# A change to a kernel

A Trainium2 kernel in Tile. Each change is traced through the code before it is run; then its result is given, and at the end why.

## The inputs

From the reference program:

~~~python
D_MODEL = 2048
BATCH = 1
SEQ = 512
DEPTH = 1
DEC_BATCH = 1
DEC_SEQ = 64
PAST_LEN = 1024
CHUNK = 64
MIX_WIDTH = D_MODEL
GLA_WIDTH = MIX_WIDTH // 2
GLA_HEADS = 4
GLA_DV = GLA_WIDTH // GLA_HEADS
GLA_DK = GLA_DV // 2
GLA_GATE_RANK = 16
GLA_GATE_NORM = 16.0
GDN_WIDTH = MIX_WIDTH - GLA_WIDTH
GDN_HEADS = 8
GDN_DV = GDN_WIDTH // GDN_HEADS
GDN_DK = 128
GDN_CONV = 4
GDN_CONV_DIM = 2 * GDN_HEADS * GDN_DK + GDN_WIDTH
D_FF = 5632
FFN_CONV = 3
N_MOD = 6
EPS = 1e-6
IN_SIZES = (GLA_HEADS * GLA_DK, GLA_HEADS * GLA_DK, GLA_WIDTH, GLA_WIDTH, GLA_GATE_RANK,
            GDN_HEADS * GDN_DK, GDN_HEADS * GDN_DK, GDN_WIDTH, GDN_WIDTH, GDN_HEADS, GDN_HEADS)
D_IN = sum(IN_SIZES)
IN_OFFSETS = tuple(int(v) for v in np.cumsum(IN_SIZES)[:-1])
kernel_name = 'hymba_gla_gdn_convglu_adaln_stream'
~~~

The reference program's inputs, by name, type and shape:

~~~text
x_prompt: float32 [1, 512, 2048]
x_sample: float32 [1, 64, 2048]
c_prompt: float32 [1, 2048]
c_sample: float32 [1, 2048]
state_gla: float32 [1, 1, 4, 128, 256]
state_gdn: float32 [1, 1, 8, 128, 128]
state_gdn_conv: float32 [1, 1, 3, 3072]
state_ffn_conv: float32 [1, 1, 2, 5632]
w_ada: float32 [1, 2048, 12288]
b_ada: float32 [1, 12288]
norm1: float32 [1, 2048]
w_in: float32 [1, 2048, 7200]
gla_wg: float32 [1, 16, 512]
gla_bg: float32 [1, 512]
gla_norm: float32 [1, 256]
gdn_conv_w: float32 [1, 4, 3072]
gdn_a_log: float32 [1, 8]
gdn_dt_bias: float32 [1, 8]
gdn_norm: float32 [1, 128]
w_out: float32 [1, 2048, 2048]
norm2: float32 [1, 2048]
w_up: float32 [1, 2048, 11264]
ffn_conv_w: float32 [1, 3, 5632]
ffn_conv_b: float32 [1, 5632]
w_down: float32 [1, 5632, 2048]
final_norm: float32 [2048]
~~~

## The kernel

This version passes the check below. Parts that the changes do not touch are left out, as marked.

~~~python
from contextlib import ExitStack, nullcontext
import numpy as np
import concourse.bass as bass
import concourse.tile as tile
from concourse import mybir
F32 = mybir.dt.float32
F32R = mybir.dt.float32r
I32 = mybir.dt.int32
AF = mybir.ActivationFunctionType
ALU = mybir.AluOpType
PSUM = bass.MemoryType.PSUM
DRAM = bass.MemoryType.DRAM
P = 128
D = 2048
KD = 16
TP, TS = 512, 64
HP, HS, HT = 256, 32, 288
NFF = 44
EPS = 1e-6
HZ, ZS = 290, 258
X_AT = (1, 2, 3, 4, 5)
AHEAD, JOB_AHEAD = 80, 80
JOB_RATE, ADA_RATE = 1.0, 0.72
TICK_US, HOP_US, DMA_US, ISSUE_US = 0.795, 0.25, 2.6, 0.5
ADA_BACKLOG, ADA_CREDIT = 1.0, 200.0
OP_US = {"V": (0.12, 1 / 960.0), "A": (0.10, 1 / 960.0), "G": (0.45, 1 / 400.0)}
ADA_AHEAD = 3
# ... lines 28 to 38 stand in the diff
B11, T1, T2, B21, T3, B22, T4 = range(7)
LEVELS = (1, 2, 4, 8, 16, 32, 64)
def _pair_mask(s):
    r = np.arange(P)
    same = (r[:, None] // (2 * s)) == (r[None, :] // (2 * s))
    m = same & ((r[:, None] // s) % 2 == 0)
    return m[:, (r // s) % 2 == 1].astype(np.float32)
def _shape_constants():
    r = np.arange(P)
    bd = (r[:, None] // 64) == (r[None, :] // 64)
    up = r[None, :] >= r[:, None]
    m = {"ident": np.eye(P)}
# ... lines 51 to 66 left out
    at, places = 0, {}
    for n in m:
        places[n] = (at, at + m[n].shape[1])
        at += m[n].shape[1]
    return places, np.concatenate(list(m.values()), 1).astype(np.float32)
CONST_AT, CONST_PACK = _shape_constants()
WAIT = "wait"
LONG = ("ident", "ones", "sel")
NARROW = ("tri", "tri2", "l127", "l63")
class Kern:
    def __init__(self, tc, ctx, i, o):
        self.tc, self.nc, self.ctx, self.i, self.o = tc, tc.nc, ctx, i, o
        self.n = 0
        self.cp = ctx.enter_context(tc.tile_pool(name="cp", bufs=1, side="left"))
# ... lines 81 to 87 left out
    def load_consts(self, pool, names):
        nc = self.nc
        a, b = CONST_AT[names[0]][0], CONST_AT[names[-1]][1]
        ct = pool.tile([P, b - a], F32, name=f"consts{a}") if pool else self.xr()[:, :b - a]
        nc.sync.dma_start(ct, self.i["consts"][:, a:b])
        for n in names:
            c0, c1 = CONST_AT[n]
            self.c[n] = ct[:, c0 - a:c1 - a]
    def name(self, s):
        self.n += 1
        return f"{s}_{self.n}"
# ... lines 99 to 106 left out
    def junk(self):
        if not self.scrap:
            self.scrap.append(self.kp.tile([P, P], F32, name="scrap"))
# ... lines 110 to 112 left out
    def rsqrt(self, out, src, n, parts=P):
        self.tv.tensor_scalar_add(out[:parts, :n], src[:parts, :n], EPS)
        self.pool.tensor_tensor(out[:parts, :n], out[:parts, :n], self.mhalf[:parts, :n], op=ALU.pow)
        self.slower("G", 0.7)
    def rsqrt_steps(self, out, src, n):
        self.rsqrt(out, src, n)
        yield from self.until()
    def transpose4(self, src4, n=4):
        ps = self.bank()
        for b in range(n):
            self.jt.transpose(ps[:, b * P:(b + 1) * P], src4[:, b], self.c["ident"])
        return ps[:, :n * P].rearrange("p (b t) -> p b t", b=n)
# ... lines 125 to 128 left out
    def gdn(self, qF, kF, x, gain, hcols, gb, s0, s_out, o_put, last_level):
        nc, c = self.nc, self.c
        V, A, T = self.jv, self.ja, self.jt
        pair = s0 is not None
# ... lines 133 to 153 left out
        for b in range(4):
            A.activation(junk, kps[:, b], AF.Square, accum_out=ss[:, b:b + 1])
            A.activation(kT[:, b], kps[:, b], AF.Copy, scale=wk[:, b:b + 1])
# ... lines 157 to 163 left out
        for b in range(4):
            A.activation(dl[:, b], dl[:, b], AF.Copy, scale=kt[:, 1, b:b + 1])
# ... lines 166 to 177 left out
        ps = self.bank().rearrange("p (b t) -> p b t", b=4)
        for b in range(4):
            T.matmul(ps[:, b], kF[:, b], kF[:, b], start=True, stop=True)
        V.tensor_tensor(a, ps, dl, op=ALU.mult)
        yield
        ps = self.bank().rearrange("p (b t) -> p b t", b=4)
        for b in range(4):
            T.matmul(ps[:, b], kF[:, b], qF[:, b], start=True, stop=True)
        V.tensor_tensor(du, ps, du, op=ALU.mult)
        V.tensor_tensor(qF, qF, gb, op=ALU.mult)
# ... lines 188 to 194 left out
        for s in (16, 32):
# ... lines 196 to 208 left out
            if s < last_level:
                A.activation(half(t, s, 0), half(self.transpose4(u), s, 0), AF.Copy)
# ... lines 211 to 225 left out
        for b in range(4):
            A.activation(vb[:, b], vps[:, b], AF.Copy, scale=kt[:, 0, b:b + 1])
# ... lines 228 to 230 left out
        for b in range(4):
            parts = [(0, P, st)] if not pair else [(0, 64, s0[2 * b]), (64, P, s0[2 * b + 1])]
            if parts[0][2] is not None:
                ps, r = self.bank(), self.half()
                for lo, hi, s_ in parts:
                    T.matmul(ps[lo:hi, :P], kF[:, b, lo:hi], s_, start=True, stop=True)
# ... lines 237 to 244 left out
            A.activation(w, ps[:, :P], AF.Copy)
            yield from self.hop()
            for n, (lo, hi, s_) in enumerate(parts):
                ps = self.bank()
                T.matmul(ps[:, :P], kT[lo:hi, b], w[lo:hi], start=True, stop=True)
                sn = self.sp.tile([P, P], F32, tag="st", bufs=3, name=self.name("st"))
                if s_ is None:
# ... lines 252 to 259 left out
            if parts[0][2] is None:
                T.matmul(ps[:, :P], du[:, b], w, start=True, stop=True)
            else:
                T.matmul(ps[:, :P], du[:, b], w, start=True, stop=False)
                for lo, hi, s_ in parts:
                    T.matmul(ps[lo:hi, :P], qF[:, b, lo:hi], s_, start=False, stop=True)
            A.activation(ops[:, b], ps[:, :P], AF.Copy, scale=rq[:, b:b + 1])
# ... lines 267 to 279 left out
        A.activation(kF, fps, AF.Copy, scale=gain)
# ... lines 281 to 285 left out
    def charge(self, key, n, extra=0.0):
        base, per = OP_US[key]
# ... lines 288 to 300 left out
        while name not in x or self.now < x[name, "at"]:
# ... lines 302 to 307 left out
        end, self.chain = self.chain + HOP_US, old
# ... lines 309 to 321 left out
    def inverse16(self, a, work):
# ... lines 323 to 331 left out
        xx, xt = [lane[:, n].rearrange("p (i j) -> p i j", i=16) for n in range(2)]
# ... lines 333 to 338 left out
        for i in range(1, 15):
            rest = slice(i + 1, 16)
            sh = [32, 15 - i, i]
            G.tensor_tensor(xt[:, rest, :i], xx[:, rest, i:i + 1].to_broadcast(sh), xx[:, i:i + 1, :i].to_broadcast(sh), op=ALU.mult)
            G.tensor_tensor(xx[:, rest, :i], xx[:, rest, :i], xt[:, rest, :i], op=ALU.add)
            yield WAIT
        G.tensor_copy(xt, xx.rearrange("p i j -> p j i"))
# ... lines 346 to 356 left out
        for w, x in enumerate((t, u)):
# ... lines 358 to 361 left out
    def gla(self, nb, qF, kF, g, x, s0, s_out, o_put):
        nc, c = self.nc, self.c
        V, A, T = self.jv, self.ja, self.jt
        pair = s0 is not None
# ... lines 366 to 370 left out
        ps = self.bank()[:, :w].rearrange("p (b t) -> p b t", b=nb)
        for b in range(nb):
            T.matmul(ps[:, b], kF[:, b], qF[:, b], start=True, stop=True)
        V.tensor_tensor(at, ps, self.bc4(c["ident"], nb), op=ALU.mult)
        yield
        for s in LEVELS:
# ... lines 377 to 383 left out
            V.tensor_tensor(ev[:, :, 0], ref, gv[:, :, 0], op=ALU.subtract)
            V.tensor_tensor(ev[:, :, 1], gv[:, :, 1], ref, op=ALU.subtract)
# ... lines 386 to 405 left out
        V.tensor_tensor(qd, qd, qF, op=ALU.mult)
# ... lines 407 to 410 left out
        V.tensor_tensor(kd.rearrange("p (n s) -> p n s", s=seg),
                        gs[:, :, seg - 1:seg].to_broadcast([P, nseg, seg]), gs, op=ALU.subtract)
# ... lines 413 to 416 left out
        V.tensor_tensor(kd3, kd3, kF, op=ALU.mult)
# ... lines 418 to 421 left out
        A.activation(kT, self.transpose4(kd3, nb), AF.Copy)
# ... lines 423 to 426 left out
        ons = [self.m()[:, :512].rearrange("p (b t) -> p b t", b=2) for _ in range(nb // 2)]
        st = None
        for b in range(nb):
# ... lines 430 to 432 left out
            first = parts[0][2] is None
            T.matmul(ops[:, b % 2], at[:, b], vT[b], start=True, stop=first)
            if not first:
                for lo, hi, s_ in parts:
                    T.matmul(ops[lo:hi, b % 2], qd[:, b, lo:hi], s_, start=False, stop=True)
            for n, (lo, hi, s_) in enumerate(parts):
                ps = self.bank()
                T.matmul(ps[:, :256], kT[lo:hi, b], vT[b][lo:hi], start=True, stop=True)
                sn = self.sp.tile([P, 256], F32, tag="sl", bufs=3, name=self.name("sl"))
                if s_ is None:
# ... lines 443 to 458 left out
        for f in range(2):
            ps = self.bank()
            for b in range(nb):
                T.transpose(ps[:, b * P:(b + 1) * P], ons[b // 2][:, b % 2, f * P:(f + 1) * P], c["ident"])
            A.activation((qd, kd3)[f], ps[:, :w].rearrange("p (b t) -> p b t", b=nb), AF.Copy, scale=self.vec("gla_norm", f))
# ... lines 464 to 472 left out
    def later(self, at, f):
        self.due.append((at, f))
    def run_due(self):
        while self.due and self.due[0][0] <= self.now:
            self.due.pop(0)[1]()
    def fewer(self, n):
        while sum(j[0].__name__ == "gdn" for j in self.jobs) > n:
            yield WAIT
    def start(self, gen, at=0.0):
        self.jobs.append([gen, max(at, self.now)])
    def spawn(self, gen):
        self.tasks.append([gen, self.now])
        self.run_tasks(self.tasks[-1:])
    def run_tasks(self, tasks):
        for j in tasks:
            self.chain = j[1]
            done = next(j[0], self) is self
            j[1], self.chain = self.chain, None
            if done:
                self.tasks.remove(j)
    def tick(self):
# ... lines 494 to 497 left out
        while self.at_job >= 1:
# ... lines 499 to 501 left out
        while self.at_ada >= 1 and self.free["V"] - self.now < ADA_BACKLOG:
            r = next(self.ada, self)
            if r is self or r is WAIT:
                break
            self.at_ada -= 1
    def job_step(self):
        for j in list(self.jobs):
            self.chain = j[1]
            r = next(j[0], self)
            j[1], self.chain = self.chain, None
            if r is self:
                self.jobs.remove(j)
            if r is not WAIT:
                return
    def drain(self):
        while self.jobs or self.tasks:
# ... lines 518 to 521 left out
    def mm6(self, ps, wh, wl, act, start, stop, halves=((0, HT), (1, HT)), bank=None):
        T = self.nc.tensor
        ah, al = act
        for x, f in ((ah, start), (al, False)):
            for h, n in halves:
                T.matmul(ps[:, h if bank is None else bank, :n], wh, x[:, h, :n], start=f, stop=False)
        for h, n in halves:
            T.matmul(ps[:, h if bank is None else bank, :n], wl, ah[:, h, :n], start=False, stop=stop)
    def gemm(self, ps, src, acts, order=None, tick=lambda: None):
        n, i = len(acts), 0
        for k0 in order or range(0, n, 8):
            k1 = min(n, k0 + 8)
            wh, wl = self.wtile(src(k0, k1))
            for k in range(k0, k1):
                self.mm6(ps, wh[:, k - k0], wl[:, k - k0], acts[k], i == 0, i == n - 1)
# ... lines 537 to 540 left out
    def split_mod(self, x, s, b, hh, hl, tmp, other=False):
        nc = self.nc
        for c, q in ((slice(0, HP), 0), (slice(HP, HT), 1)):
# ... lines 544 to 547 left out
        nc.scalar.activation(hh, tmp, AF.Copy)
        nc.vector.tensor_tensor(hl, tmp, hh.bitcast(F32), op=ALU.subtract)
    def htiles(self, k, w=HT):
        hh = self.hp.tile([P, 2, w], F32R, tag=f"hh{k}", name=self.name("hh"))
        hl = self.hp.tile([P, 2, w], F32R, tag=f"hl{k}", name=self.name("hl"))
        return hh, hl
    def hslot(self, tag, shape):
        return self.hp.tile(shape, F32, tag=tag, name=self.name("hs"))
    def load_vectors(self):
        nc, i = self.nc, self.i
        rows = lambda a: a.rearrange("(n p) -> n p", p=P)
        rows2 = lambda a: a.rearrange("i (n p) -> i n p", p=P).rearrange("i n p -> (i n) p")
        groups = [
            [("c0", rows(i["c_prompt"][0]), 16), ("c1", rows(i["c_sample"][0]), 16)],
            [("b_ada", rows(i["b_ada"][0]), 96), ("norm1", rows(i["norm1"][0]), 16), ("norm2", rows(i["norm2"][0]), 16)],
            [("gdn_conv_w", rows2(i["gdn_conv_w"][0]), 96), ("gla_bg", rows(i["gla_bg"][0]), 4),
             ("gla_norm", rows(i["gla_norm"][0]), 2), ("gdn_norm", rows(i["gdn_norm"][0]), 1)],
            [("ffn_conv_w", rows2(i["ffn_conv_w"][0][0:2]), 88)],
            [("ffn_conv_w2", rows2(i["ffn_conv_w"][0][2:3]), 44), ("ffn_conv_b", rows(i["ffn_conv_b"][0]), 44)],
            [("st_conv", rows2(i["state_gdn_conv"][0, 0]), 72)],
            [("st_ffn", rows2(i["state_ffn_conv"][0, 0]), 88)],
        ]
        cols = self.cp.tile([P, len(groups), P], F32, name="cols")
        self.vmap = {}
        places, rows_of = ("hh0", "hl0", "hh4", "hl4", "hl5", "hh4", "hl4"), {}
        def load(g):
            rt = self.hslot(places[g], [P, P])
            at = 0
            for name, ap, n in groups[g]:
                nc.sync.dma_start(rt[at:at + n], ap)
                self.vmap[name] = cols[:, g, at:at + n]
                at += n
            rows_of[g] = rt, at
        def turn(g):
            rt, at = rows_of.pop(g)
            ps = self.bank()
            nc.tensor.transpose(ps[:, :at], rt[:at], self.c["ident"][:at, :at])
            nc.vector.tensor_copy(cols[:, g, :at], ps[:, :at])
# ... lines 586 to 588 left out
    def raw(self):
        return self.wp.tile([P, 1024], F32, tag="raw", bufs=3, name=self.name("raw"))
    def raw_late(self):
        pool, tag = self.raws[self.n_raw % N_RAW]
        self.n_raw += 1
        return pool.tile([P, 1024], F32, tag=tag, name=self.name("raw"))
    def split(self, pool, src, tag, w, bufs, raw=None):
        nc = self.nc
        k, n = src.shape[1], src.shape[2]
        raw = raw or self.raw()
        hi = pool.tile([P, w], F32R, tag=tag + "h", bufs=bufs, name=self.name(tag + "h"))
        lo = pool.tile([P, w], F32R, tag=tag + "l", bufs=bufs, name=self.name(tag + "l"))
        n_ = k * n
        with self.tc.high_priority(offset=AHEAD):
            nc.sync.dma_start(raw[:, :n_].rearrange("p (k n) -> p k n", k=k), src)
            self.ta.activation(hi[:, :n_], raw[:, :n_], AF.Copy)
            self.tv.tensor_tensor(lo[:, :n_], raw[:, :n_], hi[:, :n_].bitcast(F32), op=ALU.subtract)
        return (hi[:, :n_].rearrange("p (k n) -> p k n", k=k), lo[:, :n_].rearrange("p (k n) -> p k n", k=k))
    def wtile(self, src, raw=None):
        return self.split(self.wq, src, "w", 1024, 3, raw)
    def head(self, pool):
        nc, i = self.nc, self.i
        V, A, T = nc.vector, nc.scalar, nc.tensor
# ... lines 612 to 618 stand in the diff
            for q in range(4):
                f = slice(q * 512, (q + 1) * 512)
                nc.sync.dma_start(xt[b][q][:n], i["x_prompt"][0, b * P:(b + 1) * P, f] if b < 4 else i["x_sample"][0, :, f])
        def x_square(b):
            n = P if b < 4 else TS
# ... lines 624 to 660 stand in the diff
        for s in range(2):
            A.activation(self.ct[:, s], self.vmap[f"c{s}"], AF.Silu)
            V.tensor_copy(cs[:, :, s], self.ct[:, s])
# ... lines 664 to 680 stand in the diff
                if k0 == 0:
# ... lines 682 to 729 stand in the diff
        def make(k):
            hh, hl = self.htiles(k)
# ... lines 732 to 757 stand in the diff
                    for j in range(2):
# ... lines 759 to 792 stand in the diff
        sc = Q_SCALE if name == "aq" else 1.0
        if g == 0:
# ... lines 795 to 804 stand in the diff
        self.nc.vector.tensor_tensor(
            self.mod[:, mi, k0:k0 + n], m,
            self.vec("b_ada", mi * KD + k0, n).unsqueeze(2).to_broadcast([P, n, 2]), op=ALU.add)
    def scale_mod(self, out, mi, norm, k0, n=4):
        self.nc.vector.scalar_tensor_tensor(
            out[:, k0:k0 + n], self.mod[:, mi, k0:k0 + n], 1.0,
            self.vec(norm, k0, n).unsqueeze(2).to_broadcast([P, n, 2]), op0=ALU.add, op1=ALU.mult)
    def ada_load(self, blk, k0, raw):
        w = raw().rearrange("p (k n) -> p k n", k=2)
        self.nc.sync.dma_start(w, self.i["w_ada"][0, k0 * P:(k0 + 2) * P, blk * 512:(blk + 1) * 512]
                               .rearrange("(k p) n -> p k n", p=P))
        return w
    def pause(self, at):
        while self.now < at:
            yield WAIT
    def ada_sum(self, blk, acc):
        T = self.nc.tensor
        ps = self.bank()
# ... lines 823 to 828 left out
        _, at = self.timed(self.ta.activation, rows, ps[:, :256], AF.Copy)
        yield from self.pause(at)
        pc = self.transpose4(rows.rearrange("p (b t) -> p b t", b=2), 2)
        for h in range(2):
            self.put_mod(blk // 4, 4 * (blk % 4) + 2 * h, pc.rearrange("p b (s c) -> p b s c", s=2)[:, :, :, 32 * h], 2)
    def ada_blocks(self, blocks, accs):
        V = self.tv
        todo = [(blk, k0) for blk in blocks for k0 in range(0, KD, 2)]
        got = []
        for n, (blk, k0) in enumerate(todo):
            while len(got) < min(len(todo), n + 1 + (1 if self.ending else ADA_AHEAD)):
                j = len(got)
                own = lambda: self.ap.tile([P, 1024], F32, tag="aw", bufs=2, name=self.name("aw"))
                got.append(self.ada_load(*todo[j], self.xr if j % 2 and not self.ending else own))
                if n == 0:
                    yield WAIT
            w = got[n]
            if k0 == 0:
                acc = [a() for a in accs]
            for k in range(2):
                for s in range(2):
                    col = self.ct[:, s, k0 + k:k0 + k + 1]
                    if k0 + k == 0:
                        V.tensor_scalar_mul(acc[s], w[:, k], col)
                    else:
                        V.scalar_tensor_tensor(acc[s], w[:, k], col, acc[s], op0=ALU.mult, op1=ALU.add)
                    yield
            if k0 + 2 == KD:
                yield from self.pause(self.free["V"] + HOP_US)
# ... lines 858 to 871 stand in the diff
        return s
    def mm_narrow(self, k, w):
        T = self.nc.tensor
        for n, x in enumerate(self.h[k]):
            for h in range(2):
                T.matmul(self.ps_nar[:NW, h, :HT], w, x[:, h], start=(k == 0 and n == 0), stop=(k == KD - 1 and n == 1))
    def narrow(self, pool):
        nc, i, c = self.nc, self.i, self.c
        V, A, T = nc.vector, nc.scalar, nc.tensor
        na = self.na = pool.tile([64, TP + TS], F32, name="na")
        V.tensor_copy(na[:, :TP].rearrange("p (h t) -> p h t", h=2), self.ps_nar[:64, :, :HP])
        V.tensor_copy(na[:, TP:].rearrange("p (h t) -> p h t", h=2), self.ps_nar[:64, :, HP:HT])
        self.load_consts(None, NARROW)
        g = lambda n, w=36: pool.tile([P, w], F32, name=n)
        ps = self.bank()
# ... lines 887 to 908 left out
        V.tensor_tensor(ar, ar, dt, op=ALU.add)
# ... lines 910 to 916 left out
        V.tensor_tensor(w, w, y, op=ALU.mult)
        V.tensor_tensor(ln, ln, w, op=ALU.mult)
        V.scalar_tensor_tensor(ln, ar, 0.0, ln, op0=ALU.max, op1=ALU.add)
        V.scalar_tensor_tensor(ln, ln, -1.0, al, op0=ALU.mult, op1=ALU.mult)
        ps = self.bank()
# ... lines 922 to 929 left out
        ps = self.bank()
        T.matmul(ps[:, :36], c["l127"], cum, start=True, stop=True)
        T.matmul(ps[:, 36:40], c["l63"], cum[:, 32:36], start=True, stop=True)
        last = g("last", 40)
        V.tensor_copy(last, ps[:, :40])
        self.g_egl, self.g_egs, self.g_wk, self.g_nbe = g("egl"), g("egs", 8), g("wk"), g("nbe")
        A.activation(self.g_egl, last[:, :36], AF.Exp)
        egs = self.g_egs.rearrange("p (j h) -> p j h", h=2)
        A.activation(egs[:, :, 0], last[:, 36:40], AF.Exp)
        A.activation(egs[:, :, 1], last[:, 32:36], AF.Exp)
        V.tensor_tensor(self.g_wk[:, :32], last[:, :32], cum[:, :32], op=ALU.subtract)
        V.tensor_tensor(self.g_wk[:64, 32:36], last[:64, 36:40], cum[:64, 32:36], op=ALU.subtract)
        V.tensor_tensor(self.g_wk[64:, 32:36], last[64:, 32:36], cum[64:, 32:36], op=ALU.subtract)
# ... lines 943 to 945 left out
        ps = self.bank()
        T.transpose(ps[:36, :P], cum, c["ident"])
# ... lines 948 to 954 left out
    def in_tile(self, off, order=None):
        ps = self.pgt()
        self.gemm(ps, self.w_in(off), self.h, order, tick=self.tick)
        return ps
    def put_s(self, name, col, write):
        t = self.sp.tile([P, TS], F32, tag="ts", bufs=4, name=self.name("ts"))
        write(t)
        (self.nc.sync if name == "ag" else self.nc.scalar).dma_start(self.sd[name][:, col * TS:(col + 1) * TS], t)
# ... lines 963 to 966 left out
    def gdn_conv(self, ps, t, dst, name, h, done):
        V, A = self.tv, self.ta
        cb = self.conv_in
        acc = self.ap.tile([P, 582], F32, tag="ca", bufs=1, name=self.name("ca"))
        A.activation(cb[:, 3:515].rearrange("p (h t) -> p h t", h=2), ps[:, :, :HP], AF.Copy)
        V.tensor_copy(cb[:, 518:582].rearrange("p (h t) -> p h t", h=2), ps[:, :, HP:HT])
        V.tensor_copy(cb[:, 515:518], self.vmap["st_conv"].rearrange("p (i t) -> p t i", i=3)[:, t])
        A.activation(acc[:, :579], cb[:, 0:579], AF.Copy, scale=self.vec("gdn_conv_w", t))
# ... lines 975 to 978 left out
        end = self.chain
        V.tensor_copy(self.cs[:, :, :, t], cb[:, 512:646].rearrange("p (s c) -> p s c", s=2)[:, :, 0:3])
        self.chain = end
        yield from self.until()
        A.activation(dst, acc[:, 0:512], AF.Silu)
        end = self.chain
        self.put_s(name, h, lambda s: A.activation(s, acc[:, 515:579], AF.Silu))
        done(end + HOP_US)
    def put_o(self, k, t):
        self.nc.sync.dma_start(self.od[k][:, :, :HP], t.rearrange("p b t -> p (b t)").rearrange("p (h t) -> p h t", h=2))
    def put_os(self, ks, t):
        for n, k in enumerate(ks):
            self.nc.sync.dma_start(self.od[k][:, :, HP:HT], t[:, n].rearrange("p (h t) -> p h t", h=2))
    def halves(self, ap):
        return ap.rearrange("p (h t) -> p h t", h=2)
    def gdn_heads(self):
# ... lines 995 to 997 left out
        def conv_tile(n, off, h, x):
            ps = self.ps_q0 if h == 0 and n == 0 else self.in_tile(off + h * P)
# ... lines 1000 to 1013 left out
        def vg(h, x):
# ... lines 1015 to 1017 left out
            _, at = self.timed(A.activation, self.halves(gt), ps[:, :, :HP], AF.Silu)
            self.put_s("g", h, lambda t: A.activation(self.halves(t), ps[:, :, HP:HT], AF.Silu))
# ... lines 1020 to 1023 left out
        for h in range(8):
            if h < 7:
                xs.append(qk(h + 1))
            vg(h, xs[h])
        self.start(self.gdn_samples())
        for s in range(2):
            ps = self.bank()
            nc.tensor.transpose(ps[:72, :P], self.cs[:, s].rearrange("p i t -> p (i t)"), self.c["ident"])
            rw = self.half()
            nc.vector.tensor_copy(rw[:72], ps[:72, :P])
            nc.sync.dma_start(o["ps"[s] + "_conv"][0, 0].rearrange("i (n p) -> i n p", p=P).rearrange("i n p -> (i n) p"), rw[:72])
# ... lines 1035 to 1064 left out
    def gla_gate(self, h, g, done):
        V, A, T = self.tv, self.ta, self.jt
        y, gss, ys = self.m(), self.half()[:, :TS], self.half()[:, :TS]
        one = self.c["ones"]
        parts = ((g, y, 0, TP, P), (gss, ys, TP, TS, TS))
        pss = [self.bank() for _ in parts]
        for ps, (z, t, c0, n, seg) in zip(pss, parts):
            T.matmul(ps[:, :n], self.wg[:, h * P:(h + 1) * P], self.na[:, c0:c0 + n], start=True, stop=True)
        for ps, (z, t, c0, n, seg) in zip(pss, parts):
            V.tensor_scalar_add(z, ps[:, :n], self.vec("gla_bg", h))
        yield from self.until()
        for z, t, c0, n, seg in parts:
            A.activation(t, z, AF.Abs)
        for z, t, c0, n, seg in parts:
            A.activation(t, t, AF.Exp, scale=-1.0)
        for z, t, c0, n, seg in parts:
# ... lines 1081 to 1083 left out
        for z, t, c0, n, seg in parts:
            V.scalar_tensor_tensor(t, z, 0.0, t, op0=ALU.min, op1=ALU.subtract)
            scan = lambda out, b: V.tensor_tensor_scan(out, one[:, :seg], t[:, b:b + seg], 0.0, op0=ALU.mult, op1=ALU.add)
            if n == TS:
# ... lines 1088 to 1091 left out
        done(self.chain + HOP_US)
    def gla_heads(self):
# ... lines 1094 to 1096 left out
        for h in range(4):
            self.ending = h == 3
            qk, x = [], {}
            for name, off, sc in (("aq", OFF_AQ, Q_SCALE), ("ak", OFF_AK, 1.0)):
                if (name, h) in self.early:
                    t = self.m("qkv")
                    self.nc.sync.dma_start(t, self.early[name, h])
                    qk.append(b4(t))
                    continue
                ps = self.in_tile(off + h * P)
                t = self.m("qkv")
                A.activation(self.halves(t), ps[:, :, :HP], AF.Copy, scale=sc)
                self.put_s(name, h, lambda t: A.activation(self.halves(t), ps[:, :, HP:HT], AF.Copy, scale=sc))
# ... lines 1110 to 1118 left out
            for f in range(2):
                ps = self.in_tile(OFF_AV + h * 256 + f * P)
                t = self.m("qkv")
                _, at = self.timed(A.activation, self.halves(t), ps[:, :, :HP], AF.Copy)
                self.put_s(f"av{f}", h, lambda t: A.activation(self.halves(t), ps[:, :, HP:HT], AF.Copy))
                def turn(t=t, f=f, vT=vT, x=x, h=h):
                    tp = self.transpose4(b4(t))
                    for b in range(2):
                        _, at = self.timed(A.activation, vT[b][:, :, f * P:(f + 1) * P], tp[:, 2 * b:2 * b + 2], AF.Copy)
# ... lines 1128 to 1132 left out
            for f in range(2):
                ps = self.in_tile(OFF_AR + h * 256 + f * P, (8, 0) if h == 3 and f == 1 else None)
                gt = self.m("gt")
                _, at = self.timed(A.activation, self.halves(gt), ps[:, :, :HP], AF.Silu)
# ... lines 1137 to 1144 left out
    def load_o(self, k, place):
        nc = self.nc
        raw = (self.xr, self.raw)[k % 2]()
        r = raw[:, :2 * HT].rearrange("p (h t) -> p h t", h=2)
        nc.sync.dma_start(r, self.od[k])
        hh, hl = place()
        nc.scalar.activation(hh, r, AF.Copy)
        nc.vector.tensor_tensor(hl, r, hh.bitcast(F32), op=ALU.subtract)
# ... lines 1153 to 1159 left out
        raw = self.xr()
# ... lines 1161 to 1164 left out
        ps = self.transpose4(raw[:, :512].rearrange("p (b t) -> p b t", b=4))
        nc.scalar.activation(t[:, :, :HP], ps.rearrange("p (h b) t -> p h (b t)", h=2), AF.Copy)
        ps = self.bank()
        nc.tensor.transpose(ps[:, :TS], raw[:TS, 512:512 + P], self.c["ident"][:TS, :TS])
# ... lines 1169 to 1172 left out
    def slot(self, place, dt, w=HZ):
        pool, tag = place
        return pool.tile([P, 2, w], dt, tag=tag, name=self.name("slot"))
# ... lines 1176 to 1193 left out
    def parts(self, j):
        lo, hi = self.x1[j], self.x1[j + NPAIR]
        return lo[:, 0], lo[:, 1], hi[:, 0], hi[:, 1]
    def put(self, c, j, src, place=None):
        place = place or self.places.pop(0)
        t = self.slot(place, F32R)
        self.split_z(t[:, 0], t[:, 1], src)
        self.combos[c, j] = t[:, 0], t[:, 1], place
    def split_z(self, hi, lo, src):
        self.nc.scalar.activation(hi, src, AF.Copy)
        self.nc.vector.tensor_tensor(lo, src, hi.bitcast(F32), op=ALU.subtract)
    def pair_early(self, j):
        V = self.nc.vector
        b11, b12, b21, b22 = self.parts(j)
        self.put(B11, j, b11)
        V.tensor_tensor(b11, b12, b11, op=ALU.subtract)
        self.put(T1, j, b11)
        t = self.xr()[:, :HZ]
        V.tensor_tensor(t, b22, b12, op=ALU.subtract)
        V.tensor_tensor(b12, b22, b11, op=ALU.subtract)
# ... lines 1214 to 1216 left out
        V.tensor_tensor(b21, b21, b12, op=ALU.subtract)
# ... lines 1218 to 1221 left out
        V = self.nc.vector
        b11, b12, b21, b22 = self.parts(j)
        self.put(B11, j, b11)
        V.tensor_tensor(b11, b12, b11, op=ALU.subtract)
        V.tensor_tensor(b12, b22, b12, op=ALU.subtract)
    def pair_late(self, c, j):
        V = self.nc.vector
# ... lines 1229 to 1250 left out
        V, A, T = nc.vector, nc.scalar, nc.tensor
        w = HZ // 5 * 2
        av = self.sq.rearrange("p h t -> p (h t)")
        ps = self.bank()
# ... lines 1255 to 1260 left out
        V.tensor_tensor(dg[:w], self.c["ident"][:w, :w].unsqueeze(1).to_broadcast([w, 5, w]),
                        rs[:w, :5].unsqueeze(2).to_broadcast([w, 5, w]), op=ALU.mult)
# ... lines 1263 to 1277 left out
    def up_split(self, src):
        hi, lo = [self.wq.tile([P, 1024], F32R, tag="w" + c, bufs=3, name=self.name("w" + c))
                  .rearrange("p (k n) -> p k n", k=NPAIR) for c in "hl"]
        self.nc.scalar.activation(hi, src, AF.Copy)
        self.nc.vector.tensor_tensor(lo, src, hi.bitcast(F32), op=ALU.subtract)
# ... lines 1283 to 1286 left out
    def up_first(self, t):
        s1 = self.a[t, "s1"] = self.up_s(1)
        self.nc.vector.tensor_tensor(s1, self.a[t, "a21"], self.a[t, "a22"], op=ALU.add)
    def up_prep(self, t, c):
        V, a = self.nc.vector, self.a
# ... lines 1292 to 1300 left out
                V.tensor_tensor(s2, g("s1"), g("a11"), op=ALU.subtract)
# ... lines 1302 to 1318 left out
    def up_product(self, t, c):
        if c == 0:
            self.banks = [self.bank()[:, :HZ] for _ in range(3)]
        T, (wh, wl) = self.nc.tensor, self.a.pop((t, "w", c))
        ps = self.banks[(0, 2, 1, 0, 1, 2, 1)[c]]
        for j in range(NPAIR):
            hi, lo, _ = self.combos[c, j]
# ... lines 1326 to 1330 left out
        V, A, G = nc.vector, nc.scalar, nc.gpsimd
# ... lines 1332 to 1366 left out
        V, A, cb = self.nc.vector, self.nc.scalar, self.cb
# ... lines 1368 to 1371 left out
        V = self.nc.vector
# ... lines 1373 to 1378 left out
    def up(self):
# ... lines 1380 to 1384 left out
        ahead = 2
# ... lines 1386 to 1406 left out
    def acts(self, g):
        nc, out = self.nc, []
        places = self.sets[g % 2]
        for n in range(4):
            raw, hh, hl = [self.slot(places[3 * n + i], (F32, F32R, F32R)[i], HT) for i in range(3)]
# ... lines 1412 to 1416 left out
    def down(self):
# ... lines 1418 to 1421 left out
        self.raw = self.raw_late
        places = take(KD)
# ... lines 1424 to 1427 left out
        for g in range(NFF // 4 - 1):
            for m0 in range(0, KD, 2):
                wh, wl = self.wtile(self.w_down(4 * g, m0))
                if m0 == 6:
                    ahead = self.acts(g + 1)
# ... lines 1433 to 1443 left out
    def final(self, acts, free):
# ... lines 1445 to 1448 left out
        places = 2 * wide(12)
        late = []
# ... lines 1451 to 1467 left out
    def final_w(self, m):
        src = self.w_down(NFF - 4, m)
# ... lines 1470 to 1472 left out
        raw = self.raw().rearrange("p (k n) -> p k n", k=4)
# ... lines 1474 to 1482 left out
    def final_begin(self):
# ... lines 1484 to 1491 left out
        for s in range(2):
            ps = self.bank()
            nc.tensor.transpose(ps[:88, :P], self.fs[:, s].rearrange("p i t -> p (i t)"), self.c["ident"])
            rw = self.v_tile()[:, 0, :P]
# ... lines 1496 to 1499 left out
        V, A, T = nc.vector, nc.scalar, nc.tensor
        for c0, n, y, ms in blocks:
# ... lines 1502 to 1512 left out
        for c0, n, y, ms in blocks:
# ... lines 1514 to 1526 left out
def layer_kernel(tc, i, o):
    nc = tc.nc
    with ExitStack() as ctx:
        K = Kern(tc, ctx, i, o)
# ... lines 1531 to 1542 left out
        K.hp = pool(ctx, "hp", bufs=1)
        K.wq = pool(ctx, "wq", "right", bufs=3)
        with ExitStack() as early:
            K.wp = pool(early, "wp", "right", bufs=3)
            with ExitStack() as right:
# ... lines 1548 to 1554 left out
                K.cs = K.kp.tile([P, 2, 3, 24], F32, name="cs")
# ... lines 1556 to 1580 left out
            own, late = z[:N_EXTRA - 16], z[N_EXTRA - 16:]
# ... lines 1582 to 1629 left out
    def transpose(self, out, *a):
        self.k.charge_pe(0.11)
        return self.engine.transpose(out, *a)
    def matmul(self, out, *a, **kw):
        self.k.charge_pe(0.22 * max(1.0, _size(out) / P))
        return self.engine.matmul(out, *a, **kw)
class _InTurn:
    def __init__(self, tc, engine):
        self.tc, self.engine, self.last = tc, engine, None
# ... lines 1639 to 1663 left out
    def tile(self, shape, dt, tag, name):
        return self.p.tile(shape, dt, tag=tag, bufs=self.BUFS[tag], name=name)
# ... lines 1666 to 1689 left out
~~~

## The check

Each version is built for the chip and then run in the instruction-level simulator with its race detector on. The run must end, and the outputs must be finite and agree with the reference within bounds. A version can fail by a data race, a semaphore race, a deadlock, NaN or inf, wrong values, a read of memory that it has not written, or a refusal by the build. The simulator fills memory that was never written with NaN and refuses most reads of bytes that still belong to an earlier tile. Tile gives a tile its slot at its first write; tiles of one tag take their slots in the order in which the code first writes them, while other ready work may be reordered; a deadlock over slots is found when the kernel is built.

## Change 1, to the kernel above

~~~diff
--- before.py
+++ after.py
@@ -28,11 +28,12 @@
 LATE = 3
 N_EARLY = 4
 N_EXTRA = 24
-N_HRAW, HRAW_AHEAD = 8, 3
+N_HRAW, HRAW_AHEAD = 9, 3
 N_RAW = 6
 NW = 66
 OFF_AQ, OFF_AK, OFF_AV, OFF_AR, OFF_ALR = 0, 512, 1024, 2048, 3072
 OFF_BQ, OFF_BK, OFF_BV, OFF_BG, OFF_BB = 3088, 4112, 5136, 6160, 7184
+GROUPS = ((0, 2), (2, 3), (5, 4), (9, 4), (13, 3))
 EARLY = (("q", OFF_BQ, 0), ("aq", OFF_AQ, 0), ("ak", OFF_AK, 0), ("aq", OFF_AQ, 1), ("ak", OFF_AK, 1), ("aq", OFF_AQ, 2))
 Q_SCALE = float(P) ** -0.5
 NPAIR = KD // 2
@@ -612,7 +613,8 @@
         xT = pool.tile([P, KD, 2, HT], F32, tag="xT", bufs=1, name="xT")
         places = [f"h{c}{k}" for k in range(15, 4, -1) for c in "hl"]
         slot = lambda: self.hslot(places.pop(0), [P, 512])
-        xt, ms = {}, {}
+        xt, ms, squared = {}, {}, []
+        last = lambda: nc.cur_bb.bb.instructions[-1]
         def x_load(b):
             n = P if b < 4 else TS
             xt[b] = [slot() for _ in range(4)]
@@ -624,37 +626,44 @@
             ms[b] = pool.tile([P, 8], F32, tag="ms4", bufs=2, name=self.name("ms4"))
             for q in range(4):
                 A.activation(junk[:n], xt[b][q][:n], AF.Square, scale=float(D) ** -0.5, accum_out=ms[b][:n, q:q + 1])
-        def x_scale(b):
+                squared.append(last())
+        def x_norm(b):
             n, m = P if b < 4 else TS, ms[b]
             V.tensor_reduce(m[:n, 4:5], m[:n, 0:4], axis=mybir.AxisListType.X, op=ALU.add)
             self.rsqrt(m[:, 5:6], m[:, 4:5], 1, n)
+        def x_scale(b):
+            n, m = P if b < 4 else TS, ms[b]
             for q in range(4):
                 V.tensor_scalar_mul(xt[b][q][:n], xt[b][q][:n], m[:n, 5:6])
-        def x_turn(b):
+        def x_turn(b, middle):
             n = P if b < 4 else TS
             per = 4 if b < 4 else 8
             for k0 in range(0, KD, per):
                 ps = self.pgt()[:, 0]
                 for k in range(k0, k0 + per):
-                    T.transpose(ps[:, (k - k0) * n:(k - k0 + 1) * n], xt[b][k // 4][:n, k % 4 * P:(k % 4 + 1) * P],
-                                self.c["ident"][:n, :n])
+                    with self.tc.issue_after(summed[0]) if summed else nullcontext():
+                        T.transpose(ps[:, (k - k0) * n:(k - k0 + 1) * n], xt[b][k // 4][:n, k % 4 * P:(k % 4 + 1) * P],
+                                    self.c["ident"][:n, :n])
                 even = k0 // per % 2 == 0
                 put = (lambda o, x: A.activation(o, x, AF.Copy)) if even else V.tensor_copy
-                if b < 4:
-                    put(xT[:, k0:k0 + per, b // 2, (b % 2) * P:(b % 2 + 1) * P], ps.rearrange("p (k t) -> p k t", k=per))
-                else:
-                    for h in range(2):
-                        put(xT[:, k0:k0 + per, h, HP:HT], ps.rearrange("p (k h t) -> p k h t", k=per, h=2)[:, :, h])
+                ahead = 4 * b + (8 if k0 // per < 2 else 10)
+                with self.tc.issue_after(squared[min(len(squared), ahead) - 1]):
+                    if b < 4:
+                        put(xT[:, k0:k0 + per, b // 2, (b % 2) * P:(b % 2 + 1) * P], ps.rearrange("p (k t) -> p k t", k=per))
+                    else:
+                        for h in range(2):
+                            put(xT[:, k0:k0 + per, h, HP:HT], ps.rearrange("p (k h t) -> p k h t", k=per, h=2)[:, :, h])
+                if k0 // per == 1 and middle is not None:
+                    with self.tc.issue_after(last()):
+                        middle()
         junk = slot()
         x_load(0)
+        self.load_consts(self.cp, LONG)
         x_load(1)
-        self.load_consts(self.cp, LONG)
         v_load, v_turn = self.load_vectors()
         v_load(0)
-        v_load(1)
         x_load(2)
         v_turn(0)
-        v_turn(1)
         self.ct = self.cp.tile([P, 2, KD], F32, name="ct")
         cs = pool.tile([P, KD, 32], F32, tag="cs", bufs=1, name="cs")
         nc.gpsimd.memset(cs, 0.0)
@@ -664,17 +673,27 @@
         self.mod = self.cp.tile([P, 6, KD, 2], F32, name="mod")
         s1 = self.cp.tile([P, KD, 2], F32, name="s1")
         hraw = self.hraw = lambda: pool.tile([P, 1024], F32, tag="hraw", bufs=N_HRAW, name=self.name("hraw"))
-        todo = [(g, mi, k0) for g in range(4) for mi in (1, 0) for k0 in range(0, KD, 4)]
+        todo = [(g, mi, k0) for g in range(len(GROUPS)) for mi in (1, 0) for k0 in range(0, KD, 4)]
         got = {}
+        per_tile = lambda g: 4 if GROUPS[g][1] == 2 else 2
         def ada_ahead(n):
             for j in range(len(got), min(n, len(todo))):
                 g, mi, k0 = todo[j]
-                c0 = mi * D + g * 512
-                got[j] = [hraw().rearrange("p (k n) -> p k n", k=2) for _ in range(2)]
+                (m0, nm), per = GROUPS[g], per_tile(g)
+                c0, w = mi * D + m0 * P, nm * P
+                got[j] = [hraw()[:, :per * w].rearrange("p (k n) -> p k n", k=per) for _ in range(4 // per)]
                 for h, raw in enumerate(got[j]):
-                    k1 = k0 + 2 * h
-                    nc.sync.dma_start(raw, i["w_ada"][0, k1 * P:(k1 + 2) * P, c0:c0 + 512].rearrange("(k p) n -> p k n", p=P))
+                    k1 = k0 + per * h
+                    nc.sync.dma_start(raw, i["w_ada"][0, k1 * P:(k1 + per) * P, c0:c0 + w].rearrange("(k p) n -> p k n", p=P))
+        def ada_fill():
+            while len(got) < len(todo):
+                held = sum(len(x) for x in got.values() if x)
+                if held + 4 // per_tile(todo[len(got)][0]) > N_HRAW - 1:
+                    return
+                ada_ahead(len(got) + 1)
         def modulation(g):
+            (m0, nm), per = GROUPS[g], per_tile(g)
+            w = nm * P
             for n in range(8 * g, 8 * g + 8):
                 _, mi, k0 = todo[n]
                 ada_ahead(n + 1)
@@ -682,48 +701,58 @@
                     ps = self.bank()
                 for k in (2, 3, 0, 1):
                     with self.tc.issue_after(last) if k == 0 else nullcontext():
-                        T.matmul(ps[32 * k:32 * k + 32], cs[:, k0 + k], got[n][k // 2][:, k % 2], start=(k0 == 0), stop=(k0 == KD - 4))
+                        T.matmul(ps[32 * k:32 * k + 32, :w], cs[:, k0 + k], got[n][k // per][:, k % per], start=(k0 == 0), stop=(k0 == KD - 4))
                     last = nc.cur_bb.bb.instructions[-1]
+                summed[:] = [last]
                 got[n] = None
-                ada_ahead(n + 1 + HRAW_AHEAD)
+                ada_fill()
                 if k0 + 4 < KD:
                     yield
                     continue
                 rw = pool.tile([P, 512], F32, tag="rw", bufs=1, name=self.name("rw"))
-                V.tensor_copy(rw, ps)
+                V.tensor_copy(rw[:, :w], ps[:, :w])
                 if g > 0:
                     yield
-                pc = self.transpose4(rw.rearrange("p (b t) -> p b t", b=4))
-                m = pool.tile([P, 4, 2], F32, tag="msum", bufs=2, name=self.name("msum"))
+                pc = self.transpose4(rw[:, :w].rearrange("p (b t) -> p b t", b=nm), nm)
+                m = pool.tile([P, 4, 2], F32, tag="msum", bufs=2, name=self.name("msum"))[:, :nm]
                 V.tensor_reduce(m, pc.rearrange("p b (j q) -> p b q j", j=4)[:, :, 0:2], axis=mybir.AxisListType.X, op=ALU.add)
-                self.put_mod(mi, 4 * g, m)
+                self.put_mod(mi, m0, m, nm)
                 if mi == 1:
-                    self.scale_mod(s1, 1, "norm1", 4 * g)
-        first = modulation(0)
-        ada_ahead(1)
-        x_load(3)
-        ada_ahead(2)
-        x_load(4)
-        for g in (2, 3, 4):
-            v_load(g)
-        late = [lambda: v_turn(2), lambda: v_turn(3), lambda: v_load(5), lambda: v_turn(4), lambda: v_load(6), lambda: v_turn(5), lambda: v_turn(6)]
-        for b in range(5):
-            if b == 0:
-                x_square(0)
-            x_scale(b)
-            if b < 4:
-                x_square(b + 1)
-            x_turn(b)
-            if b > 0:
-                next(first)
-        for _ in first:
-            pass
-        pairs = [(g, e) for g in range(4) for e in range(0, len(EARLY), 2)]
+                    self.scale_mod(s1, 1, "norm1", m0, nm)
+        pairs = [(g, e) for g in range(len(GROUPS)) for e in range(0, len(EARLY), 2)]
         self.h, raws = [], {}
         def w_ahead(n):
             for j in range(len(raws), min(n, len(pairs))):
                 g, e = pairs[j]
-                raws[j] = self.pair_load([off + h * P for _, off, h in EARLY[e:e + 2]], 4 * g)
+                raws[j] = self.pair_load([off + h * P for _, off, h in EARLY[e:e + 2]], *GROUPS[g]), GROUPS[g][1]
+        first, summed = modulation(0), []
+        ada_ahead(2)
+        x_load(3)
+        x_load(4)
+        ada_ahead(4)
+        v_load(1)
+        ada_ahead(7)
+        w_ahead(1)
+        nar = self.narrow_load(*GROUPS[0])
+        x_square(0)
+        x_norm(0)
+        x_scale(0)
+        x_square(1)
+        for b in range(5):
+            if b < 4:
+                x_norm(b + 1)
+            if b < 3:
+                x_square(b + 2)
+            x_turn(b, (lambda b=b: x_scale(b + 1)) if b < 4 else None)
+            if b > 0:
+                next(first)
+            if b == 3:
+                v_turn(1)
+        for _ in first:
+            pass
+        nar = self.narrow_split(pool, nar)
+        late = [lambda: [v_load(g) for g in (2, 3, 4)], lambda: v_turn(2), lambda: v_turn(3), lambda: (v_turn(4), v_load(5), v_load(6)),
+                lambda: v_turn(5), lambda: v_turn(6)]
         w_ahead(2)
         ps_nar = self.ps_nar = self.pm.tile([P, 2, 512], F32, tag="nar", bufs=1, name="ps_nar")
         accs = [pool.tile([P, 2, HT], F32, tag=f"acc{e}", bufs=1, name=f"acc{e}") for e in range(len(EARLY))]
@@ -732,26 +761,32 @@
             tmp = pool.tile([P, 2, HT], F32, tag="tmp", bufs=2, name=self.name("tmp"))
             self.split_mod(xT[:, k], s1[:, k], self.mod[:, 0, k], hh, hl, tmp, k in (1, 3))
             self.h.append((hh, hl))
-        nar = self.narrow_w(pool, 0)
-        for g in range(4):
-            mods = modulation(g + 1) if g < 3 else iter(())
-            ks = range(4 * g, 4 * g + 4)
+        for g, (m0, nm) in enumerate(GROUPS):
+            ks = range(m0, m0 + nm)
+            end = g == len(GROUPS) - 1
+            mods = iter(()) if end else modulation(g + 1)
+            units = nm * len(EARLY)
+            done = stepped = 0
+            def product(e, j, k):
+                nonlocal done, stepped
+                self.mm6(ps[j], w[j][0][:, k - m0], w[j][1][:, k - m0], self.h[k], k == m0, k == ks[-1])
+                done += 1
+                while stepped < 10 and stepped * (units - nm) < 10 * done:
+                    next(mods, None)
+                    stepped += 1
             for e in range(0, len(EARLY), 2):
-                w = self.pair_split(raws[3 * g + e // 2])
+                w = self.pair_split(*raws[3 * g + e // 2])
                 ps = [self.pgt() for _ in range(2)]
                 if e == 0:
                     for k in ks:
                         if k == len(self.h):
                             make(k)
-                        self.mm_narrow(k, nar[:, k % 4])
+                        self.mm_narrow(k, nar[:, k - m0])
                         for j in range(2):
-                            self.mm6(ps[j], w[j][0][:, k % 4], w[j][1][:, k % 4], self.h[k], k == 4 * g, k == 4 * g + 3)
+                            product(e, j, k)
                         if k == ks[1]:
                             w_ahead(3 * g + 3)
-                        next(mods, None)
-                        if late:
-                            late.pop(0)()
-                    if g == 3:
+                    if end:
                         raw = self.xr()
                         self.ps_nar = raw[:, :2 * HT].rearrange("p (h t) -> p h t", h=2)
                         V.tensor_copy(self.ps_nar[:64], ps_nar[:64, :, :HT])
@@ -759,34 +794,31 @@
                         self.sum_early(j, g, ps[j], accs[j])
                     continue
                 for j in range(2):
-                    if e == 4 and g < 3 and j == 0:
-                        nar = self.narrow_w(pool, 4 * g + 4)
+                    if e == 4 and not end and j == 0:
+                        nar = self.narrow_split(pool, self.narrow_load(*GROUPS[g + 1]))
                     for k in ks:
-                        if e == 4 and g < 3 and j == 1 and k % 2 == 0:
-                            make(4 * g + 4 + k % 4 // 2)
-                        self.mm6(ps[j], w[j][0][:, k % 4], w[j][1][:, k % 4], self.h[k], k == 4 * g, k == 4 * g + 3)
-                        if k % 2 == 1:
-                            next(mods, None)
-                        if k == ks[1]:
-                            if late:
-                                late.pop(0)()
-                            if j == 0:
-                                w_ahead(3 * g + e // 2 + 3)
+                        if e == 4 and not end and j == 1 and k - m0 < 2:
+                            make(len(self.h))
+                        product(e, j, k)
+                        if g > 0 and e == 2 and late:
+                            late.pop(0)()
+                        if k == ks[1] and j == 0:
+                            w_ahead(3 * g + e // 2 + 3)
                     self.sum_early(e + j, g, ps[j], accs[e + j])
             for _ in mods:
                 pass
-    def pair_load(self, offs, k0):
-        raw = self.raw()
+    def pair_load(self, offs, k0, n):
+        raw, w = self.raw(), n * P
         for e, off in enumerate(offs):
-            self.nc.sync.dma_start(raw[:, e * 512:(e + 1) * 512].rearrange("p (k n) -> p k n", k=4), self.w_in(off)(k0, k0 + 4))
+            self.nc.sync.dma_start(raw[:, e * w:(e + 1) * w].rearrange("p (k n) -> p k n", k=n), self.w_in(off)(k0, k0 + n))
         return raw
-    def pair_split(self, raw):
-        nc = self.nc
-        hi, lo = [self.wq.tile([P, 1024], F32R, tag="w" + c, bufs=3, name=self.name("w" + c)) for c in "hl"]
+    def pair_split(self, raw, n):
+        nc, w = self.nc, n * P
+        hi, lo = [self.wq.tile([P, 1024], F32R, tag="w" + c, bufs=3, name=self.name("w" + c))[:, :2 * w] for c in "hl"]
         with self.tc.high_priority(offset=AHEAD):
-            nc.scalar.activation(hi, raw, AF.Copy)
-            nc.vector.tensor_tensor(lo, raw, hi.bitcast(F32), op=ALU.subtract)
-        return [[x[:, e * 512:(e + 1) * 512].rearrange("p (k n) -> p k n", k=4) for x in (hi, lo)] for e in range(2)]
+            nc.scalar.activation(hi, raw[:, :2 * w], AF.Copy)
+            nc.vector.tensor_tensor(lo, raw[:, :2 * w], hi.bitcast(F32), op=ALU.subtract)
+        return [[x[:, e * w:(e + 1) * w].rearrange("p (k n) -> p k n", k=n) for x in (hi, lo)] for e in range(2)]
     def sum_early(self, e, g, ps, acc):
         nc = self.nc
         name, _, h = EARLY[e]
@@ -795,10 +827,10 @@
             nc.scalar.activation(acc, ps[:, :, :HT], AF.Copy, scale=sc)
             return
         out = acc
-        if g == 3 and name == "q":
+        if g == len(GROUPS) - 1 and name == "q":
             out = self.ps_q0 = self.xr()[:, :2 * HT].rearrange("p (h t) -> p h t", h=2)
         nc.vector.scalar_tensor_tensor(out, ps[:, :, :HT], sc, acc, op0=ALU.mult, op1=ALU.add)
-        if g == 3 and name != "q":
+        if g == len(GROUPS) - 1 and name != "q":
             nc.sync.dma_start(self.halves(self.early[name, h]), acc[:, :, :HP])
             nc.sync.dma_start(self.halves(self.sd[name][:, h * TS:(h + 1) * TS]), acc[:, :, HP:])
     def put_mod(self, mi, k0, m, n=4):
@@ -858,14 +890,16 @@
                 yield from self.ada_sum(blk, acc)
     def w_in(self, off):
         return lambda k0, k1: self.i["w_in"][0, k0 * P:k1 * P, off:off + P].rearrange("(k p) n -> p k n", p=P)
-    def narrow_w(self, pool, k0):
-        nc = self.nc
+    def narrow_load(self, k0, n):
         raw = self.hraw()
-        s = pool.tile([P, 4, NW], F32R, tag="nar", bufs=2, name=self.name("nar"))
-        r = raw[:, :128].rearrange("p (k n) -> p k n", k=4)
+        r = raw[:, :32 * n].rearrange("p (k n) -> p k n", k=n)
         for c, off in ((0, OFF_ALR), (16, OFF_BB)):
-            nc.sync.dma_start(r[:, :, c:c + 16], self.i["w_in"][0, k0 * P:(k0 + 4) * P, off:off + 16]
-                              .rearrange("(k p) n -> p k n", p=P))
+            self.nc.sync.dma_start(r[:, :, c:c + 16], self.i["w_in"][0, k0 * P:(k0 + n) * P, off:off + 16]
+                                   .rearrange("(k p) n -> p k n", p=P))
+        return r, n
+    def narrow_split(self, pool, src):
+        nc, (r, n) = self.nc, src
+        s = pool.tile([P, 4, NW], F32R, tag="nar", bufs=2, name=self.name("nar"))[:, :n]
         nc.gpsimd.memset(s.bitcast(F32), 0.0)
         nc.scalar.activation(s[:, :, 0:32], r, AF.Copy)
         nc.vector.tensor_tensor(s[:, :, 32:64], r, s[:, :, 0:32].bitcast(F32), op=ALU.subtract)
~~~

### Trace

1. Hunks in order:
 - Constants: `N_HRAW` 8→9; new `GROUPS = ((0, 2), (2, 3), (5, 4), (9, 4), (13, 3))`.
 - `head`, x part: `squared`, `last`, `x_norm` split from `x_scale`; `x_turn(b, middle)` with `issue_after` on PE, ACT and V (tag `ms4`, pgt banks, `xT`).
 - Vector loads: `v_load(1)`/`v_turn(1)` move later.
 - `ada_ahead`, new `ada_fill`, `modulation` (tag `hraw`, `bank()`, `rw`, `msum`) take widths `nm * P`.
 - Start-up order: `w_ahead(1)`, narrow load, x loop; `late` is rewritten.
 - Product loop over `GROUPS`: `product` steps `mods`; `make` and `late.pop` move (tags `hh{k}`, `hl{k}`, `nar`, `raw`).
 - `pair_load`, `pair_split`, `narrow_load`, `narrow_split` take the group size; `sum_early` tests `g == len(GROUPS) - 1`.

2. New names. `last` is a lambda in `head`; inside `modulation`, `last = nc.cur_bb...` makes a separate local, set at k=2 before its use at k=0. `summed` and `squared` are lists bound in `head` before `x_turn` or the generator runs, and `summed[:] = [last]` mutates without rebinding. `nonlocal done, stepped` finds `done = stepped = 0` in `head`. No name is read before it is bound.

3. Do the `issue_after` edges ever point forward? At `x_turn(0)` squares 0, 1 and 2 exist, so `squared` has 12 entries and `ahead` is 8 or 10. At b=2 it has 20 against 16 or 18. At b=3 and b=4 `min(len(squared), ahead)` caps at 20. The PE edge goes to the last matmul of an earlier `next(first)`. The `middle()` edge goes to the odd put, a `V.tensor_copy`. All targets are earlier instructions, so these edges alone make no cycle.

4. `ms4`, bufs=2. ms[2] is first written by `x_square(2)` in trip b=0; ms[0] was last read by `x_scale(0)` before the loop. ms[3] at b=1 follows `x_scale(1)`, called inside `x_turn(0)`. ms[4] at b=2 follows `x_scale(2)` inside `x_turn(1)`. Every slot is released by earlier instructions.

5. `hraw`, 9 slots. Group 0 has nm=2, so `per` is 4 and each item takes one tile of 4*256 = 1024 columns. `ada_ahead(2)`, `(4)`, `(7)` take 7 tiles and `narrow_load` one: 8. After n=0, `held` is 6 and 6+1 ≤ 8, so item 7 is loaded: items 0 to 7 plus the narrow tile make 9. Then held 7+2 = 9 > 8 returns. After n=1: held 6+2 = 8, item 8 is loaded, and live tiles are 6+2+1 = 9. After n=7: items 8, 9, 10 hold 6, item 11 makes 8, plus the narrow tile 9. The bound `> N_HRAW - 1` keeps a slot for the narrow tile, and each reused slot was last read by matmuls or by `narrow_split`, earlier in the code. It holds.

6. Modulation widths. `ps[32 * k:32 * k + 32, :w]` is written and only `ps[:, :w]` is copied, then `transpose4(..., nm)` reads nm blocks; `m` is cut to `[:, :nm]`. Nothing unwritten is read. `put_mod` first runs in the fourth `next(first)`, at b=4 (n=3, k0=12), and reads `b_ada`; `v_turn(1)` ran at b=3. That read is also covered.

7. Staging tiles of the vectors against activation tiles. `places` is unchanged: `("hh0", "hl0", "hh4", "hl4", "hl5", "hh4", "hl4")`, through `hslot` in `K.hp`, opened with `bufs=1`. `htiles(k)` takes tags `hh{k}`, `hl{k}` in the same pool. So groups 2 and 5 share one slot with `self.h[4][0]`, and groups 3 and 6 with `self.h[4][1]`. The question is whether vector groups 2 to 6 are all loaded before `make(4)`.

8. Before the change: g=0 covered k 0..3. `late` was popped four times at e=0, twice at e=2, once at e=4 j=0, seven in all. `make(4)` came at e=4, j=1. The staging tiles went first.

9. After the change, g=0 (ks 0, 1): the pop is under `if g > 0 and e == 2 and late`, so none happens. At e=0 `make(0)` and `make(1)` run. At e=4, j=1, `k - m0 < 2` is true for k=0 and 1, so `make(len(self.h))` makes 2 and 3; `len(self.h)` is 4.

10. g=1 (ks 2, 3, 4), e=0: at k=2 and k=3 the test `k == len(self.h)` is false; at k=4 it is true, so `make(4)` runs and `split_mod` first writes the `hh4` and `hl4` tiles. Only then, at e=2, j=0, after `product` for k=2, does `late.pop(0)()` call `v_load(2)`, `v_load(3)`, `v_load(4)`. The first two ask for new tiles of tags `hh4` and `hl4`, which h[4] holds.

11. When is h[4] released? `in_tile` runs `self.gemm(ps, self.w_in(off), self.h, order, ...)` for every tile of `gdn_heads` and `gla_heads`, reading `acts[k]` for all 16 k. So the DMA of `v_load(2)` must wait until the last of those products.

12. Can those products finish without `v_load(2)`? Group 2 holds `gdn_conv_w`. `gdn_conv` reads it in `A.activation(acc[:, :579], cb[:, 0:579], AF.Copy, scale=self.vec("gdn_conv_w", t))`. `cb` is the single buffer `self.conv_in`: the next conv tile's copy out of PSUM must wait until that read of `cb` is done. Its PSUM tile then stays unread, and the limited pgt slots stop the later GEMMs. Group 2 also holds `gla_bg`, read in `gla_gate`. Besides, `turn(2)` takes a `bank()` tile whose first write stands ahead, in code order, of all later tiles of that tag. The cycle is: v_load(2) → release of h[4] → last GEMM → PSUM slots → gdn_conv → `gdn_conv_w` → v_turn(2) → v_load(2).

13. Could reordering save it? Slots of one tag go by order of first write in the code, and `make(4)` precedes `v_load(2)` on every schedule. `hl5` of `v_load(4)` is no escape: `make(5)` comes later, at e=4, j=1, but groups 2 and 3 are already stuck.

14. Remaining places. `pair_split` slices `[:, :2 * w]`, at most 1024; `narrow_split` memsets the n rows it uses; GROUPS ends at 13+3 = 16. The `raw` tiles: `w_ahead` runs at most a few pairs ahead, as before. No fault is found there.

15. Weighing: the `hraw` accounting and the ordering edges hold. The moved `late` pops put the staging tiles of `hh4`/`hl4` behind the long-lived h[4], a circular wait on every schedule. The forecast is a deadlock over slots, found at build.

Verdict before the run: it deadlocks (chance of passing: 4 in 100).

### Result

The version deadlocked.

~~~text
DeadlockException: Deadlock detected!
Tile slot_1786_12099 (needed by I-12103, InstMemset from kernel.py::1198) is waiting for a slot of tag 'hh0' of pool 'hp' (bufs=1); all of that tag's slots are held by hh_81_529.
Tile slot_1848_12371 (needed by I-12375, InstMemset from kernel.py::1198) is waiting for a slot of tag 'hh1' of pool 'hp' (bufs=1); all of that tag's slots are held by hh_89_569.
Tile slot_1824_12253 (needed by I-12257, InstMemset from kernel.py::1198) is waiting for a slot of tag 'hl0' of pool 'hp' (bufs=1); all of that tag's slots are held by hl_82_530.
Tile slot_1862_12458 (needed by I-12462, InstMemset from kernel.py::1198) is waiting for a slot of tag 'hl1' of pool 'hp' (bufs=1); all of that tag's slots are held by hl_90_570.
Tile slot_1873_12548 (needed by I-12552, InstMemset from kernel.py::1198) is waiting for a slot of tag 'hh2' of pool 'hp' (bufs=1); all of that tag's slots are held by hh_124_729.
Tile slot_1883_12636 (needed by I-12640, InstMemset from kernel.py::1198) is waiting for a slot of tag 'hl2' of pool 'hp' (bufs=1); all of that tag's slots are held by hl_125_730.
Tile slot_1891_12707 (needed by I-12711, InstMemset from kernel.py::1198) is waiting for a slot of tag 'hh3' of pool 'hp' (bufs=1); all of that tag's slots are held by hh_127_742.
Tile slot_1899_12778 (needed by I-12782, InstMemset from kernel.py::1198) is waiting for a slot of tag 'hl3' of pool 'hp' (bufs=1); all of that tag's slots are held by hl_128_743.
Tile nar_278_1587 (needed by I-1588, InstMemset from kernel.py::903) is waiting for a slot of tag 'nar' of pool 'head' (bufs=2); all of that tag's slots are held by nar_180_986, nar_233_1289.
Tile hs_157_887 (needed by I-888, InstDMACopy from kernel.py::578) is waiting for a slot of tag 'hh4' of pool 'hp' (bufs=1); all of that tag's slots are held by hh_142_822.
[cut]
~~~

## Why change 1 failed

Another version passed the same check. Against the failing version:

~~~diff
--- before.py
+++ after.py
@@ -28,7 +28,7 @@
 LATE = 3
 N_EARLY = 4
 N_EXTRA = 24
-N_HRAW, HRAW_AHEAD = 9, 3
+N_HRAW = 9
 N_RAW = 6
 NW = 66
 OFF_AQ, OFF_AK, OFF_AV, OFF_AR, OFF_ALR = 0, 512, 1024, 2048, 3072
@@ -570,7 +570,7 @@
         ]
         cols = self.cp.tile([P, len(groups), P], F32, name="cols")
         self.vmap = {}
-        places, rows_of = ("hh0", "hl0", "hh4", "hl4", "hl5", "hh4", "hl4"), {}
+        places, rows_of = ("hh0", "hl0", "hl15", "hh14", "hl14", "hh13", "hl13"), {}
         def load(g):
             rt = self.hslot(places[g], [P, P])
             at = 0
@@ -751,8 +751,7 @@
         for _ in first:
             pass
         nar = self.narrow_split(pool, nar)
-        late = [lambda: [v_load(g) for g in (2, 3, 4)], lambda: v_turn(2), lambda: v_turn(3), lambda: (v_turn(4), v_load(5), v_load(6)),
-                lambda: v_turn(5), lambda: v_turn(6)]
+        late = [lambda g=g: v_turn(g) for g in range(2, 7)]
         w_ahead(2)
         ps_nar = self.ps_nar = self.pm.tile([P, 2, 512], F32, tag="nar", bufs=1, name="ps_nar")
         accs = [pool.tile([P, 2, HT], F32, tag=f"acc{e}", bufs=1, name=f"acc{e}") for e in range(len(EARLY))]
@@ -800,11 +799,15 @@
                         if e == 4 and not end and j == 1 and k - m0 < 2:
                             make(len(self.h))
                         product(e, j, k)
-                        if g > 0 and e == 2 and late:
+                        if g == 0 and e == 4:
+                            v_load(2 + 2 * j + k)
+                        if g == 1 and e == 2 and late:
                             late.pop(0)()
                         if k == ks[1] and j == 0:
                             w_ahead(3 * g + e // 2 + 3)
                     self.sum_early(e + j, g, ps[j], accs[e + j])
+            if g == 0:
+                v_load(6)
             for _ in mods:
                 pass
     def pair_load(self, offs, k0, n):
~~~

The message names the pair: `hs_157_887`, needed by a `InstDMACopy`, waits for `hh4`, held by `hh_142_822`. `places` stages vector groups 2 and 5 in `hh4` and groups 3 and 6 in `hl4`, the tags of `self.h[4]`, with one slot each.

With `GROUPS`, g=0 covers k 0 and 1, and its e=4 block makes h[2] and h[3]. At g=1, e=0, k=4 `make(4)` takes both tags. The first `late.pop(0)()`, the `v_load(2)` one, comes only at e=2. Its slot waits for h[4], which every `gemm` over `self.h` still reads.

`nar_278` waiting behind `nar_180` and `nar_233` shows the stall already in the head loop. Likely `turn(2)`'s `bank()` tile, first written by a transpose of the missing rows, stands before the banks of the rest of `modulation(2)`; `bank` is not printed. The rule, slots in order of first write in the code, comes with the check.

The old kernel called `v_load(2)` to `v_load(4)` before the loop and popped all seven `late` entries before `make(4)`.

The repair stages in `hl15`, `hh14`, `hl14`, `hh13`, `hl13`, loads groups 2 to 6 during g=0 and turns them at g=1, long before `make(13)`. This cures it. The new `places` belong to it: with the old ones and the new schedule, groups 2 and 5 would both be loaded into `hh4` before `make(4)` in the code but turned only at g=1, e=2, after it, so `make(4)` would have to wait for those turns.

On a chip. The build stops while the instructions are being ordered, so no program exists and nothing reaches a chip.

The trace in hindsight. Step 10 decided it: `make(4)` at g=1, e=0, k=4, ahead of the first pop at e=2. The message confirms it with `hs_157_887` and `hh_142_822`.

Step 11 is false in one detail: `in_tile` does not run for every tile of `gdn_heads` and `gla_heads`, since the first q tile comes from `self.ps_q0` and the `aq` and `ak` tiles in `self.early` are loaded back by DMA. The other tiles still read all 16 of `self.h`, so its conclusion stands. The recounts hold: nine `hraw` tiles, 12 and 20 entries of `squared`, `put_mod` first at b=4, seven old pops.

Step 12 gives two ways round the cycle. The `nar` line shows the stall before `gdn_heads`, so the one introduced by "Besides", through `bank()`, is likely the first to close; the one through `gdn_conv` lies further on. Both rest on left-out lines: `bank`, the pgt slots and `self.conv_in`. Step 14 left the `raw` tiles at "as before" without a count.

To carry over. When a loop is regrouped or deferred work moves, list the scratch tiles that borrow tags from long-lived tiles, and check that each borrower's first write and last read still come in the code before the long-lived tile's first write.
